# A change to a kernel

A Trainium2 kernel in Tile. Each change is traced through the code before it is run; then its result is given, and at the end why.

## The inputs

From the reference program:

~~~python
D_MODEL = 1024
BATCH = 1
SEQ = 1024
DEPTH = 2
DEC_BATCH = 1
DEC_SEQ = 32
PAST_LEN = 1024
CHUNK = 64
N_EVEN = (DEPTH + 1) // 2
N_ODD = DEPTH // 2
POOL_GROUPS = 4
POOL_WINDOWS = (2, 4, 8, 16)
POOL_WIDTH = D_MODEL // 2
POOL_GROUP_DIM = POOL_WIDTH // POOL_GROUPS
POOL_HIST = max(POOL_WINDOWS) - 1
ATT_WIDTH = D_MODEL // 2
ATT_HEADS = 8
ATT_HEAD_DIM = ATT_WIDTH // ATT_HEADS
LEFT_CHUNKS = 8
BAND = LEFT_CHUNKS * CHUNK
REL_CLIP = 128
ML_WIDTH = D_MODEL
ML_HEADS = 4
ML_HEAD_DIM = ML_WIDTH // ML_HEADS
EVEN_IN = 2 * POOL_WIDTH + 4 * ATT_WIDTH
ODD_IN = 5 * ML_WIDTH + 2 * ML_HEADS
RMS_EPS = 1e-6
LN_EPS = 1e-6
kernel_name = "chunk_pool_band_mlstm_stream"
_drawn_inputs = setup_inputs
def setup_inputs(seed: int = 0) -> dict:
    key = jax.random.key(seed)
    ks = jax.random.split(key, 20)
    nrm = jax.random.normal
    f32 = jnp.float32
    cache_rows = min(BAND, PAST_LEN)
    b_i = 0.1 * nrm(ks[16], (N_ODD, ML_HEADS), f32)
    b_f = jnp.linspace(3.0, 6.0, ML_HEADS, dtype=f32)[None, :] + 0.1 * nrm(ks[17], (N_ODD, ML_HEADS), f32)
    return {
        "x_prompt": nrm(ks[0], (BATCH, SEQ, D_MODEL), f32),
        "x_sample": nrm(ks[1], (DEC_BATCH, DEC_SEQ, D_MODEL), f32),
        "cache_pool": nrm(ks[2], (N_EVEN, DEC_BATCH, POOL_HIST, POOL_WIDTH), f32),
        "cache_k": nrm(ks[3], (N_EVEN, DEC_BATCH, cache_rows, ATT_HEADS, ATT_HEAD_DIM), f32),
        "cache_v": nrm(ks[4], (N_EVEN, DEC_BATCH, cache_rows, ATT_HEADS, ATT_HEAD_DIM), f32),
        "state_C": 0.05 * nrm(ks[5], (N_ODD, DEC_BATCH, ML_HEADS, ML_HEAD_DIM, ML_HEAD_DIM), f32),
        "state_n": 0.5 * jnp.abs(nrm(ks[6], (N_ODD, DEC_BATCH, ML_HEADS, ML_HEAD_DIM), f32)),
        "state_m": nrm(ks[7], (N_ODD, DEC_BATCH, ML_HEADS), f32),
        "norm_pre": 1.0 + 0.05 * nrm(ks[8], (DEPTH, D_MODEL), f32),
        "norm_post": 1.0 + 0.05 * nrm(ks[9], (DEPTH, D_MODEL), f32),
        "w_in_even": nrm(ks[10], (N_EVEN, D_MODEL, EVEN_IN), f32) * D_MODEL ** -0.5,
        "w_pool_mix": nrm(ks[11], (N_EVEN, POOL_GROUPS, POOL_GROUP_DIM, POOL_GROUP_DIM), f32) * POOL_GROUP_DIM ** -0.5,
        "pool_scale": 1.0 + 0.1 * nrm(ks[12], (N_EVEN, POOL_WIDTH), f32),
        "rel_bias": 0.5 * nrm(ks[13], (N_EVEN, ATT_HEADS, 2 * REL_CLIP + 1), f32),
        "w_out_even": nrm(ks[14], (N_EVEN, POOL_WIDTH + ATT_WIDTH, D_MODEL), f32) * (POOL_WIDTH + ATT_WIDTH) ** -0.5,
        "w_in_odd": nrm(ks[15], (N_ODD, D_MODEL, ODD_IN), f32) * D_MODEL ** -0.5,
        "b_gate_odd": jnp.concatenate([b_i, b_f], axis=-1),
        "mlstm_norm": 1.0 + 0.05 * nrm(ks[18], (N_ODD, ML_WIDTH), f32),
        "w_out_odd": nrm(ks[19], (N_ODD, ML_WIDTH, D_MODEL), f32) * ML_WIDTH ** -0.5,
    }
def setup_inputs(seed=0):
    import zlib
    import numpy as np
    out = dict(_drawn_inputs(seed))
    spreads = {}
    factors = {}
    for name, (base, spread) in spreads.items():
        noise = np.random.default_rng([zlib.crc32(name.encode()), seed]).standard_normal(out[name].shape)
        drawn = base * np.exp(spread * noise) if base else spread * noise
        out[name] = __import__('jax').numpy.asarray(drawn.astype(out[name].dtype))
    for name, factor in factors.items():
        out[name] = (out[name] * factor).astype(out[name].dtype)
    return out
~~~

## The kernel

This version passes the check below. Parts that the changes do not touch are left out, as marked.

~~~python
import concourse.bass as bass
import concourse.tile as tile
from concourse import bass_isa, mybir
from concourse.masks import make_identity
F32 = mybir.dt.float32
F32R = mybir.dt.float32r
AF = mybir.ActivationFunctionType
ALU = mybir.AluOpType
PSUM = bass.MemoryType.PSUM
DRAM = bass.MemoryType.DRAM
SEQ = 1024
DEC = 32
T = SEQ + DEC
GR = [(0, 384), (384, 384), (768, 288)]
NEG = -3.0e38
NPAIR = 4
NH1 = 4
NCH = 9
def clen(c):
    return 128 if c < 8 else DEC
class Net:
    def __init__(self, tc, io):
        self.tc = tc
        self.nc = tc.nc
        self.io = io
    def consts(self):
        nc, io = self.nc, self.io
        cp = self.cp
        self.vec = cp.tile([128, 48], F32, name="vec")
        nc.sync.dma_start(out=self.vec, in_=io["vec"])
        self.g_pre = [self.vec[:, 0:8], self.vec[:, 8:16]]
        self.g_post = [self.vec[:, 16:24], self.vec[:, 24:32]]
        self.gain = self.vec[:, 32:40]
        self.scale = self.vec[:, 40:44]
        self.bgate = self.vec[:, 44:45]
    def consts2(self):
        nc, io, cp = self.nc, self.io, self.cp
        self.ident = cp.tile([128, 128], F32, name="ident")
        make_identity(nc, self.ident)
        self.ones = cp.tile([128, 128], F32, name="ones")
        nc.gpsimd.memset(self.ones, 1.0)
        self.mhalf = cp.tile([128, NCH], F32, name="mhalf")
        nc.gpsimd.memset(self.mhalf, -0.5)
        self.hscale = cp.tile([128, 4], F32, name="hscale")
        nc.vector.tensor_scalar(out=self.hscale, in0=self.scale, scalar1=0.5, scalar2=None, op0=ALU.mult)
        self.qgain = cp.tile([128, 8], F32, name="qgain")
        nc.vector.tensor_scalar(out=self.qgain, in0=self.gain, scalar1=0.25, scalar2=None, op0=ALU.mult)
        self.tri = cp.tile([128, 128], F32, name="tri")
        nc.gpsimd.memset(self.tri, 1.0)
        self.causal(self.tri, 128)
    def causal(self, t, n):
        self.nc.gpsimd.affine_select(out=t, in_=t, compare_op=ALU.is_ge, fill=0.0, base=0, pattern=[[1, n]],
                                     channel_multiplier=-1)
    def load_w(self, src, keep=None, eng=None, parts=False):
        nc = self.nc
        eng = eng or nc.vector
        if keep is None:
            wh = self.wp.tile([128, 8, 128], F32R, name="wh")
            wl = self.wp.tile([128, 8, 128], F32R, name="wl")
        else:
            wh = self.lp.tile([128, 8, 128], F32R, name=f"wh{keep}")
            wl = self.lp.tile([128, 8, 128], F32R, name=f"wl{keep}")
        def part(i):
            k = slice(4 * i, 4 * i + 4)
            wr = self.wp.tile([128, 4, 128], F32, name="wr", bufs=2)
            nc.sync.dma_start(out=wr, in_=src[:, k])
            nc.scalar.copy(out=wh[:, k], in_=wr)
            eng.tensor_tensor(out=wl[:, k], in0=wr, in1=wh[:, k].bitcast(F32), op=ALU.subtract)
        if parts:
            return (wh, wl), [lambda: part(0), lambda: part(1)]
        part(0)
        part(1)
        return wh, wl
    def mm3(self, p, w, x, ks, first, last):
        nc = self.nc
        wh, wl = w
        xh, xl = x
        for i, k in enumerate(ks):
            nc.tensor.matmul(out=p, lhsT=wl[:, k], rhs=xh[:, k], start=first and i == 0, stop=False)
            nc.tensor.matmul(out=p, lhsT=wh[:, k], rhs=xl[:, k], start=False, stop=False)
            nc.tensor.matmul(out=p, lhsT=wh[:, k], rhs=xh[:, k], start=False, stop=last and i == len(ks) - 1)
    def dense(self, w, xs, evac, groups=(0, 1, 2)):
        for gi in groups:
            s, n = GR[gi]
            p = self.pd.tile([128, 512], F32, name="pd")
            self.mm3(p[:, :n], w, xs[gi], range(8), True, True)
            evac(gi, s, n, p)
    def later(self, take, xs, make, after=None):
        box = {}
        def step(gi):
            if gi == 0:
                box["w"] = take()
                box["ev"] = make()
            self.dense(box["w"], xs, box["ev"], (gi,))
            if gi == 2 and after is not None:
                after()
        self.fills += [lambda gi=gi: step(gi) for gi in range(3)]
    def fill(self, n=1):
        for _ in range(n):
            if self.fills:
                self.fills.pop(0)()
    def fill_all(self):
        self.fill(len(self.fills))
    def new_x(self, gi):
        n = GR[gi][1]
        xh = self.xp.tile([128, 8, n], F32R, name=f"xh{gi}")
        xl = self.xp.tile([128, 8, n], F32R, name=f"xl{gi}")
        return xh, xl
    def rnorm(self, acc, n, out, col=None):
        nc = self.nc
        p = self.pn.tile([128, 512], F32, name="pm")
        nf, rem = n // 128, n % 128
        nq = nf + (rem > 0)
        for c in range(nq):
            L = min(128, n - 128 * c)
            nc.tensor.matmul(out=p[:L, 400 + c:401 + c], lhsT=acc[:, 128 * c:128 * c + L], rhs=self.ones[:, 0:1], start=True, stop=True)
        ms = self.tp.tile([128, 4], F32, name="rn_a", bufs=2)
        y = self.tp.tile([128, 4], F32, name="rn_b", bufs=2) if col is None else col
        u = self.tp.tile([128, 4], F32, name="rn_c", bufs=2)
        if rem:
            nc.vector.memset(ms, 1.0)
            nc.vector.tensor_scalar(out=ms[:rem, nf:nq], in0=p[:rem, 400 + nf:400 + nq], scalar1=1.0 / 1024, scalar2=1e-6,
                                    op0=ALU.mult, op1=ALU.add)
        nc.vector.tensor_scalar(out=ms[:, :nf], in0=p[:, 400:400 + nf], scalar1=1.0 / 1024, scalar2=1e-6, op0=ALU.mult, op1=ALU.add)
        self.rsqrt(y[:, :nq], ms[:, :nq], u[:, :nq])
        for c in range(nq):
            L = min(128, n - 128 * c)
            nc.tensor.matmul(out=p[:, 128 * c:128 * c + L], lhsT=y[:L, c:c + 1].to_broadcast([L, 128]), rhs=self.ident[:L, :L],
                             start=True, stop=True)
        nc.scalar.copy(out=out, in_=p[:, :n])
    def rsqrt(self, y, x, u):
        nc = self.nc
        nc.gpsimd.tensor_tensor(out=y, in0=x, in1=self.mhalf[:, 0:x.shape[1]], op=ALU.pow)
        nc.vector.tensor_tensor(out=u, in0=y, in1=y, op=ALU.mult)
        nc.vector.scalar_tensor_tensor(out=u, in0=u, scalar=-0.5, in1=x, op0=ALU.mult, op1=ALU.mult)
        nc.vector.scalar_tensor_tensor(out=y, in0=u, scalar=1.5, in1=y, op0=ALU.add, op1=ALU.mult)
    def sumsq(self, acc, src, n, first):
        nc = self.nc
        if first:
            nc.scalar.activation(out=acc, in_=src, func=AF.Square)
        else:
            t = self.tp.tile([128, 384], F32, name="sqt", bufs=2)
            nc.scalar.activation(out=t[:, :n], in_=src, func=AF.Square)
            nc.gpsimd.tensor_tensor(out=acc, in0=acc, in1=t[:, :n], op=ALU.add)
    def split_x(self, x, k, src, g, eng=None):
        nc = self.nc
        eng = eng or nc.vector
        xh, xl = x
        if g is None:
            nc.scalar.copy(out=xh[:, k], in_=src)
            eng.tensor_tensor(out=xl[:, k], in0=src, in1=xh[:, k].bitcast(F32), op=ALU.subtract)
        else:
            nc.scalar.mul(out=xh[:, k], in_=src, mul=g[:, k:k + 1])
            nc.vector.scalar_tensor_tensor(out=xl[:, k], in0=src, scalar=g[:, k:k + 1], in1=xh[:, k].bitcast(F32),
                                           op0=ALU.mult, op1=ALU.subtract)
    def load_x0(self, gi, xs, between=()):
        nc = self.nc
        s, n = GR[gi]
        xv = self.io["x"].rearrange("(k p) t -> p k t", p=128)
        x = self.new_x(gi)
        xs[gi] = x
        acc = self.tp.tile([128, 384], F32, name="acc", bufs=2)
        raws = []
        between = list(between)
        for k2 in range(0, 8, 2):
            xr = self.lp.tile([128, 2, 384], F32, name="st", bufs=4)
            if between:
                for k in (k2, k2 + 1):
                    nc.sync.dma_start(out=xr[:, k - k2, :n], in_=xv[:, k, s:s + n])
                    self.split_x(x, k, xr[:, k - k2, :n], self.g_pre[0])
                    if between:
                        between.pop(0)()
            else:
                nc.sync.dma_start(out=xr[:, :, :n], in_=xv[:, k2:k2 + 2, s:s + n])
                for k in (k2, k2 + 1):
                    self.split_x(x, k, xr[:, k - k2, :n], self.g_pre[0])
            raws.append(xr)
        for k in range(8):
            self.sumsq(acc[:, :n], raws[k // 2][:, k % 2, :n], n, k == 0)
        return acc
    def bias_table(self):
        nc, io = self.nc, self.io
        ext = self.dr.tile([8, 384], F32, name="ext")
        e = self.lq.tile([8, 384], F32, name="rg", bufs=1)
        nc.sync.dma_start(out=e[:, 0:257], in_=io["rel"])
        nc.vector.tensor_copy(out=e[:, 257:384], in_=e[:, 256:257].to_broadcast([8, 127]))
        nc.sync.dma_start(out=ext, in_=e)
        self.ext = self.dr.tile([8, 128, 384], F32, name="extr")
        for h in range(8):
            nc.sync.dma_start(out=self.ext[h], in_=ext[h:h + 1, :].to_broadcast([128, 384]))
        self.far = self.cp.tile([128, 8], F32, name="far")
        nc.sync.dma_start(out=self.far, in_=io["far"].to_broadcast([128, 8]))
    def row(self):
        return self.la.tile([128, T], F32, name="row", bufs=2)
    def scaled(self, dst, sc=None):
        nc, r = self.nc, self.r0
        def ev(gi, s, n, p):
            if sc is None:
                nc.vector.tensor_tensor(out=dst[:, s:s + n], in0=p[:, :n], in1=r[:, s:s + n], op=ALU.mult)
            else:
                nc.vector.scalar_tensor_tensor(out=dst[:, s:s + n], in0=p[:, :n], scalar=sc, in1=r[:, s:s + n],
                                               op0=ALU.mult, op1=ALU.mult)
        return ev
    def gated(self, dst):
        nc, r = self.nc, self.r0
        def ev(gi, s, n, p):
            d = dst[:, s:s + n]
            nc.vector.tensor_tensor(out=d, in0=p[:, :n], in1=r[:, s:s + n], op=ALU.mult)
            th = self.tp.tile([128, 384], F32, name="th", bufs=2)
            nc.scalar.activation(out=th[:, :n], in_=d, func=AF.Tanh, scale=0.5)
            nc.vector.scalar_tensor_tensor(out=d, in0=th[:, :n], scalar=1.0, in1=d, op0=ALU.add, op1=ALU.mult)
        return ev
    def v_tokens(self, vT, pr):
        nc, io = self.nc, self.io
        vt = self.lp.tile([128, 13, 192], F32, name="vt", bufs=1)
        nc.gpsimd.memset(vt[:, :, 64:128], 2.0)
        cv = io["cv"].rearrange("(b p) c -> p b c", p=128)
        for e in range(2):
            c0 = pr * 128 + e * 64
            nc.sync.dma_start(out=vt[:, 9:13, e * 128:e * 128 + 64], in_=cv[:, :, c0:c0 + 64])
        v4 = vt.rearrange("p b (t c) -> p b t c", c=64)
        for b0 in (0, 4, 8):
            p = self.pm.tile([128, 512], F32, name="pm")
            for b in range(b0, min(b0 + 4, NCH)):
                L = clen(b)
                q = p[:L, (b - b0) * 128:(b - b0) * 128 + 128]
                nc.tensor.transpose(q, vT[:, 128 * b:128 * b + L], self.ident)
                nc.scalar.mul(out=v4[:L, b, 0::2, :], in_=q.rearrange("p (t c) -> p t c", c=64), mul=self.rcol[:L, b:b + 1])
        for e in range(2):
            c0 = pr * 128 + e * 64
            cs = slice(e * 128, e * 128 + 64)
            nc.sync.dma_start(out=io["vo"][0:512, c0:c0 + 64].rearrange("(b p) c -> p b c", p=128), in_=vt[:, 4:8, cs])
            nc.sync.dma_start(out=io["vo"][512:544, c0:c0 + 64], in_=vt[:DEC, 8, cs])
        return vt
    def stacked(self, src, nm):
        nc = self.nc
        res = []
        for e in range(2):
            t = self.lp.tile([128, SEQ], F32R, name=f"{nm}{e}", bufs=1)
            hi = slice(64 * e, 64 * e + 64)
            lo = slice(64 - 64 * e, 128 - 64 * e)
            nc.scalar.copy(out=t[hi], in_=src[hi, :SEQ])
            nc.vector.tensor_tensor(out=t[lo], in0=src[hi, :SEQ], in1=t[hi].bitcast(F32), op=ALU.subtract)
            res.append(t)
        return res
    def swapped(self, src, nm):
        nc = self.nc
        res = []
        for e in range(2):
            t = self.lp.tile([128, SEQ], F32R, name=f"{nm}{e}", bufs=1)
            nc.scalar.copy(out=t[0:64], in_=src[e][64:128].bitcast(F32))
            nc.vector.tensor_copy(out=t[64:128], in_=src[e][0:64].bitcast(F32))
            res.append(t)
        return res
    def att_s(self, pr, e, hf, Q, KA, KB, B):
# ... lines 256 to 260 left out
        tiles = []
        banks = (((0,), (1, 3), (2,)),) if hf == 0 else (((0, 2), (3,), (1,)), ((4,), (5, 7), (6,)))
        for group in banks:
            st = self.lp.tile([128, 1280], F32, name="st", bufs=4)
            tiles.append((st, [j for js in group for j in js]))
            off = 0
            for js in group:
                p = self.ps.tile([128, 512], F32, name="ps")
                w = 0
                fars = []
                for j in js:
                    a, b = max(128 * j, q0), min(128 * j + 640, q1)
                    n = b - a
                    dst = st[:, off + w:off + w + n]
                    place[j] = (dst, a, b)
                    ks = slice(128 * j, 128 * j + 128)
                    nc.tensor.matmul(out=p[:, w:w + n], lhsT=KB[e][:, ks], rhs=Q[e][:, a:b], start=True, stop=False)
                    nc.tensor.matmul(out=p[:, w:w + n], lhsT=KA[e][:, ks], rhs=Q[e][:, a:b], start=False, stop=True)
                    ra = a - 128 * j
                    m = min(max(256 - ra, 0), n)
                    if m > 0:
                        nc.vector.tensor_tensor(out=dst[:, :m], in0=p[:, w:w + m], in1=B[:, e, ra:ra + m], op=ALU.add)
                    if m < n:
                        if fars and fars[-1][1] == w + m:
                            fars[-1][1] = w + n
                        else:
                            fars.append([w + m, w + n])
                    w += n
                for a, b in fars:
                    nc.scalar.activation(out=st[:, off + a:off + b], in_=p[:, a:b], func=AF.Identity, bias=far)
                for j in js:
                    dst, a, b = place[j]
                    if b - 128 * j == 640:
                        nc.gpsimd.memset(dst[0:64, b - a - 64:b - a], NEG)
                off += w
        mx = self.lp.tile([128, 512], F32, name="mx", bufs=2)
        if hf == 0:
            nc.vector.tensor_copy(out=mx[:, 0:128], in_=place[0][0][:, 0:128])
            nc.vector.tensor_tensor(out=mx[:, 128:512], in0=place[0][0][:, 128:512], in1=place[1][0], op=ALU.max)
            rest = [2, 3]
        else:
            nc.vector.tensor_tensor(out=mx, in0=place[3][0], in1=place[4][0], op=ALU.max)
            rest = [2, 1, 0, 5, 6, 7]
        for j in rest:
            dst, a, b = place[j]
            nc.vector.tensor_tensor(out=mx[:, a - q0:b - q0], in0=mx[:, a - q0:b - q0], in1=dst, op=ALU.max)
        mb = self.lp.tile([128, 512], F32, name="mb", bufs=1)
        nc.gpsimd.partition_all_reduce(mb, mx, 128, bass_isa.ReduceOp.max)
        for st, js in tiles:
            for j in js:
                dst, a, b = place[j]
                nc.vector.tensor_tensor(out=dst, in0=dst, in1=mb[:, a - q0:b - q0], op=ALU.subtract)
            nc.scalar.activation(out=st, in_=st, func=AF.Exp)
        return place
    def att_pv(self, e, hf, place, vt, od):
        nc = self.nc
        q0 = 512 * hf
        pv = self.pv.tile([128, 512], F32, name="pv")
        order = [0, 1, 2, 3] if hf == 0 else [3, 2, 1, 0, 4, 5, 6, 7]
        for i, j in enumerate(order):
            dst, a, b = place[j]
            nc.tensor.matmul(out=pv[:, a - q0:b - q0], lhsT=vt[:, j, 64 * e:64 * e + 128], rhs=dst,
                             start=(i == 0), stop=(i == len(order) - 1))
        self.att_take(e, pv, *od, 512)
    def att_take(self, e, pv, o, d, n):
        nc = self.nc
        own, other = slice(64 * e, 64 * e + 64), slice(64 - 64 * e, 128 - 64 * e)
        nc.scalar.copy(out=o[own, :n], in_=pv[own, :n])
        nc.scalar.copy(out=d[own, :n], in_=pv[other, :n])
    def att_new(self):
        o = self.lq.tile([128, 512], F32, name="ro", bufs=1)
        d = self.lq.tile([128, 512], F32, name="rg", bufs=1)
        return o, d
    def att_out(self, pr, od, q0, q1, gate):
        nc = self.nc
        n = q1 - q0
        o, d = od
        nc.gpsimd.tensor_tensor(out=o[:, :n], in0=o[:, :n], in1=gate[:, q0:q1], op=ALU.mult)
        nc.vector.reciprocal(out=d[:, :n], in_=d[:, :n])
        nc.vector.tensor_tensor(out=o[:, :n], in0=o[:, :n], in1=d[:, :n], op=ALU.mult)
        r0 = 512 + 128 * pr
        nc.sync.dma_start(out=self.mix[r0:r0 + 128, q0:q1], in_=o[:, :n])
    def att_sample(self, pr, qT, kT, vt, B, gate):
        nc, io = self.nc, self.io
        ck = self.lp.tile([128, 512], F32, name="ck", bufs=1)
        nc.sync.dma_start(out=ck, in_=io["ckT"][128 * pr:128 * pr + 128, :])
        qd = self.lp.tile([128, 2, DEC], F32, name="qd", bufs=1)
        nc.gpsimd.memset(qd, 0.0)
        kn = self.lp.tile([128, DEC], F32, name="kn", bufs=1)
        nc.vector.tensor_copy(out=kn, in_=kT[:, SEQ:T])
        for e in range(2):
            nc.vector.tensor_copy(out=qd[64 * e:64 * e + 64, e], in_=qT[64 * e:64 * e + 64, SEQ:T])
        def rest():
            p = self.ps.tile([128, 512], F32, name="ps")
            p5 = p[:, 0:320].rearrange("p (b e t) -> p b e t", b=5, e=2)
            for b in range(4):
                nc.tensor.matmul(out=p5[:, b], lhsT=ck[:, 128 * b:128 * b + 128], rhs=qd, start=True, stop=True)
            nc.tensor.matmul(out=p5[:DEC, 4], lhsT=kn, rhs=qd, start=True, stop=True)
            ss = self.lp.tile([128, 5, 2, DEC], F32, name="ss", bufs=1)
            nc.gpsimd.memset(ss[:, 4], NEG)
# ... lines 361 to 365 left out
            m = self.lp.tile([128, 2, DEC], F32, name="sm", bufs=1)
            mb = self.lp.tile([128, 2, DEC], F32, name="smb", bufs=1)
# ... lines 368 to 373 left out
            for e in range(2):
                pv = self.pv.tile([128, 512], F32, name="pv")
                for b in range(5):
                    kn_ = 128 if b < 4 else DEC
                    blk = 9 + b if b < 4 else 8
                    nc.tensor.matmul(out=pv[:, :DEC], lhsT=vt[:kn_, blk, 64 * e:64 * e + 128], rhs=ss[:kn_, b, e],
                                     start=(b == 0), stop=(b == 4))
                self.att_take(e, pv, *od, DEC)
            self.att_out(pr, od, SEQ, T, gate)
        return rest
    def pool_sums(self, g, u):
        nc, io = self.nc, self.io
        w = 2 << g
        L = 15 + SEQ + 15 + DEC
        tmp = self.la.tile([128, 2, L], F32, name="qT", bufs=1)
# ... lines 389 to 392 left out
        while sh < w:
            dst = tmp[:, i % 2]
            lo += sh
            nc.gpsimd.tensor_tensor(out=dst[:, lo:L], in0=src[:, lo:L], in1=src[:, lo - sh:L - sh], op=ALU.add)
            src = dst
            sh *= 2
            i += 1
        nc.vector.tensor_tensor(out=src[:, 15:15 + w - 1], in0=src[:, 15:15 + w - 1], in1=self.cnt[:, g, :w - 1], op=ALU.mult)
        for a, n in ((15, SEQ), (30 + SEQ, DEC)):
            nc.vector.scalar_tensor_tensor(out=u[:, a:a + n], in0=src[:, a:a + n], scalar=1.0 / w, in1=u[:, a:a + n],
                                           op0=ALU.mult, op1=ALU.subtract)
    def pool_mix(self, g, u, gate):
        nc, io = self.nc, self.io
        wm = self.lq.tile([128, 128], F32, name="wm", bufs=1)
        nc.sync.dma_start(out=wm, in_=io["wmix"][g])
        for s, n in GR:
            p = self.pm.tile([128, 512], F32, name="pm")
            for a, b in ((s, min(s + n, SEQ)), (max(s, SEQ), s + n)):
                if a < b:
                    o = 15 if a < SEQ else 30
                    nc.tensor.matmul(out=p[:, a - s:b - s], lhsT=wm, rhs=u[:, o + a:o + b], start=True, stop=True)
            mo = gate[:, s:s + n]
            nc.vector.scalar_tensor_tensor(out=mo, in0=p[:, :n], scalar=self.hscale[:, g:g + 1], in1=mo, op0=ALU.mult, op1=ALU.mult)
            if g != 0:
                nc.sync.dma_start(out=self.mix[128 * g:128 * g + 128, s:s + n], in_=mo)
    def layer0(self):
        nc, io, tc = self.nc, self.io, self.tc
        w0 = io["w0"]
        U, Qc, Kc, Vc, GP, GA = 0, 4, 8, 12, 16, 20
        seq = [Vc, Qc, Kc, GA, U + 3, GP + 3, Vc + 1, Qc + 1, Kc + 1, GA + 1, U + 2, GP + 2, Vc + 2, Qc + 2, Kc + 2, GA + 2,
               U + 1, Vc + 3, Qc + 3, Kc + 3, GA + 3, GP + 1, U, GP]
        self.weng = nc.gpsimd
        w, parts = self.load_w(w0[seq[0]], parts=True)
        self.wq = [w]
        nxt = [1]
        def take(want):
            assert seq[nxt[0] - 1] == want
            if nxt[0] < len(seq):
                self.wq.append(self.load_w(w0[seq[nxt[0]]], None, self.weng))
            nxt[0] += 1
            return self.wq.pop(0)
        xs = {}
        accs = [self.load_x0(0, xs, [parts[0], lambda: None, lambda: None, parts[1]])]
        self.consts2()
        self.r0 = self.tp.tile([128, T], F32, name="r", bufs=1)
        self.rcol = self.cp.tile([128, NCH], F32, name="rcol")
        for gi in range(3):
            s, n = GR[gi]
            if gi:
                accs.append(self.load_x0(gi, xs))
            self.rnorm(accs[gi][:, :n], n, self.r0[:, s:s + n], self.rcol[:, 3 * gi:3 * gi + 3])
        self.bias_table()
        self.mix = self.dr.tile([1024, T], F32, name="mix")
        self.cnt = self.cp.tile([128, 4, 15], F32, name="cnt")
        for g in range(4):
            w = 2 << g
            for t in range(w - 1):
                nc.gpsimd.memset(self.cnt[:, g, t:t + 1], float(w) / (t + 1))
        self.fills = []
        rows = {}
        pools = {}
        def do_v(pr):
            def make():
                v = rows["v", pr] = self.row()
                def ev(gi, s, n, p):
                    nc.scalar.copy(out=v[:, s:s + n], in_=p[:, :n])
                return ev
            self.later(lambda: take(Vc + pr), xs, make)
        def do_q(pr):
            def make():
                rows["q", pr] = self.row()
                return self.scaled(rows["q", pr], 0.125)
            self.later(lambda: take(Qc + pr), xs, make)
        def do_u(g):
            c0 = 128 * g
            def make():
                u = self.lq.tile([128, 15 + SEQ + 15 + DEC], F32, name="u", bufs=1)
                pools["u", g] = u
                nc.gpsimd.memset(u[:, 0:15], 0.0)
                nc.sync.dma_start(out=u[:, 15 + SEQ:30 + SEQ], in_=io["cpT"][c0:c0 + 128])
                def ev(gi, s, n, p):
                    for a, b in ((s, min(s + n, SEQ)), (max(s, SEQ), s + n)):
                        if a < b:
                            o = 15 if a < SEQ else 30
                            nc.vector.tensor_tensor(out=u[:, o + a:o + b], in0=p[:, a - s:b - s], in1=self.r0[:, a:b], op=ALU.mult)
                return ev
            def after():
                u = pools["u", g]
                nc.sync.dma_start(out=io["uo"][c0:c0 + 128, 0], in_=u[:, SEQ:15 + SEQ])
                nc.sync.dma_start(out=io["uo"][c0:c0 + 128, 1], in_=u[:, 30 + SEQ + 17:30 + SEQ + 32])
                self.pool_sums(g, u)
            self.later(lambda: take(U + g), xs, make, after)
        def do_gp(g):
            def make():
                pools["gp", g] = self.lq.tile([128, T], F32, name="gp", bufs=1)
                return self.gated(pools["gp", g])
            self.later(lambda: take(GP + g), xs, make, lambda: self.pool_mix(g, pools["u", g], pools["gp", g]))
        for pr in range(NPAIR):
            if pr == 0:
                do_v(0)
                do_q(0)
            self.fill_all()
            vt = self.v_tokens(rows["v", pr], pr)
            qT = rows["q", pr]
            Q = self.stacked(qT, "qa")
            kT = self.row()
            self.dense(take(Kc + pr), xs, self.scaled(kT))
            nc.sync.dma_start(out=io["ko"][128 * pr:128 * pr + 128], in_=kT[:, 512:T])
            KA = self.stacked(kT, "ka")
            KB = self.swapped(KA, "kb")
            B = self.lp.tile([128, 2, 256], F32, name="B", bufs=1)
# ... lines 504 to 507 left out
            gate = self.lp.tile([128, T], F32, name="ga", bufs=1)
            samp = self.att_sample(pr, qT, kT, vt, B, gate)
            self.dense(take(GA + pr), xs, self.gated(gate))
            if pr < 2:
                do_u(3 - pr)
                do_gp(3 - pr)
                do_v(pr + 1)
                do_q(pr + 1)
            elif pr == 2:
                do_u(1)
                do_v(3)
                do_q(3)
            else:
                do_gp(1)
                do_u(0)
                do_gp(0)
            def S(e, hf):
                return self.att_s(pr, e, hf, Q, KA, KB, B)
# ... lines 526 to 542 left out
    def out_proj(self, wsrc, gpost, late, resid, finish, ytiles=(), nx0=4, nopen=2):
        nc = self.nc
        mv = self.mix.rearrange("(k p) t -> p k t", p=128)
        early = [k for k in range(8) if k not in late]
        steps = []
        ws = []
        ytiles = list(ytiles)
        for gi in range(3):
            s, n = GR[gi]
            x = self.new_x(gi)
            for k in early + list(late):
                if k in late:
                    src = late[k][:, s:s + n]
                else:
                    xr = self.tp.tile([128, 384], F32, name="xr", bufs=2)
                    nc.sync.dma_start(out=xr[:, :n], in_=mv[:, k, s:s + n])
                    src = xr[:, :n]
                self.split_x(x, k, src, None, nc.gpsimd if gi < 2 and k % 2 == 0 else None)
            acc = self.tp.tile([128, 384], F32, name="acc", bufs=2)
            ys = []
            def evac(m, p):
                if gi == 0 and ytiles:
                    y = ytiles.pop(0)
                else:
                    y = self.lp.tile([128, 384], F32, name="y", bufs=11)
                ys.append(y)
                nc.scalar.mul(out=y[:, :n], in_=p, mul=gpost[:, m:m + 1])
                self.sumsq(acc[:, :n], p, n, m == 0)
            batches = [list(range(nopen))] + [[m] for m in range(nopen, 8)] if gi == 0 else [[m] for m in range(8)]
            for ms in batches:
                opened = []
                for m in ms:
                    if gi == 0:
                        ws.append(self.load_w(wsrc[m], None if m < 2 else m))
                    w = ws[m]
                    p = self.pd.tile([128, 512], F32, name="pd")[:, :n]
                    self.mm3(p, w, x, early, True, False)
                    opened.append((m, w, p))
                for m, w, p in opened:
                    self.mm3(p, w, x, list(late), False, True)
                    evac(m, p)
                for _ in range(2):
                    if steps:
                        steps.pop(0)()
            while steps:
                steps.pop(0)()
            r = self.lp.tile([128, 384], F32, name="rp", bufs=1)
            def one(k, gi=gi, s=s, n=n, ys=ys, acc=acc, r=r):
                if k == 0:
                    self.rnorm(acc[:, :n], n, r[:, :n])
                y = ys[k][:, :n]
                x0 = self.lp.tile([128, 384], F32, name="x0", bufs=nx0)
                nc.sync.dma_start(out=x0[:, :n], in_=resid[128 * k:128 * k + 128, s:s + n])
                nc.vector.tensor_tensor(out=y, in0=y, in1=r[:, :n], op=ALU.mult)
                nc.vector.tensor_tensor(out=y, in0=y, in1=x0[:, :n], op=ALU.add)
                finish(gi, k, y)
            steps = [lambda k=k, one=one: one(k) for k in range(8)]
        return steps
    def gate_weights(self):
        nc, wp = self.nc, self.wp
        wr = wp.tile([128, 8, 64], F32, name="wr", bufs=2)
        nc.sync.dma_start(out=wr, in_=self.io["w1g"])
        wh = wp.tile([128, 8, 128], F32R, name="wh")
        nc.scalar.copy(out=wh[:, :, 0:64], in_=wr)
        nc.vector.tensor_tensor(out=wh[:, :, 64:128], in0=wr, in1=wh[:, :, 0:64].bitcast(F32), op=ALU.subtract)
        return wh
    def gate_rows(self, xs, wh, gr, gis):
        nc, io, lp = self.nc, self.io, self.lp
        for gi in gis:
            s, n = GR[gi]
            xh, xl = xs[gi]
            p = self.pd.tile([128, 512], F32, name="pd")
            for k in range(8):
                nc.tensor.matmul(out=p[:, :n], lhsT=wh[:, k], rhs=xl[:, k], start=(k == 0), stop=False)
                nc.tensor.matmul(out=p[:, :n], lhsT=wh[:, k], rhs=xh[:, k], start=False, stop=(k == 7))
            d = gr[:, s:s + n]
            nc.scalar.copy(out=d, in_=p[64:128, :n])
            nc.vector.tensor_tensor(out=d, in0=p[0:64, :n], in1=d, op=ALU.add)
            nc.vector.tensor_tensor(out=d, in0=d, in1=self.r0[0:64, s:s + n], op=ALU.mult)
            nc.vector.tensor_scalar(out=d, in0=d, scalar1=self.bgate[0:64], scalar2=None, op0=ALU.add)
    def gates(self, gr):
        nc, io, lp = self.nc, self.io, self.lp
        p = self.pm.tile([128, 512], F32, name="pm")
        for c in range(NCH):
            L = clen(c)
            nc.tensor.transpose(p[:L, 36 * c:36 * c + 36], gr[0:36, 128 * c:128 * c + L], self.ident[0:36, 0:36])
        gt = lp.tile([128, NCH, 36], F32, name="gt", bufs=1)
# ... lines 630 to 633 left out
        def small(nm, bufs=1):
            return lp.tile([128, NCH, 4], F32, name=nm, bufs=bufs)
# ... lines 636 to 648 left out
        p = self.pm.tile([128, 512], F32, name="pm")
# ... lines 650 to 653 left out
        bl = lp.tile([4, NCH], F32, name="g_bl", bufs=1)
        crow = self.la.tile([4, T], F32, name="row", bufs=2)
        for c0, c1 in ((0, 4), (4, 8), (8, 9)):
            p = self.pm.tile([128, 512], F32, name="pm")
            w = 0
            for c in range(c0, c1):
                L = clen(c)
# ... lines 661 to 663 left out
        p = self.pm.tile([128, 512], F32, name="pm")
        for c in range(NCH):
            L = clen(c)
            nc.tensor.matmul(out=p[0:4, c:c + 1], lhsT=lf[:L, c], rhs=self.ones[:L, 0:1], start=True, stop=True)
        nc.vector.tensor_copy(out=bl, in_=p[0:4, 0:NCH])
        mst = lp.tile([4, 1], F32, name="g_m0", bufs=1)
        nc.sync.dma_start(out=mst, in_=io["stm"])
        dl = lp.tile([4, T], F32, name="go", bufs=1)
# ... lines 672 to 674 left out
        M = lp.tile([4, T], F32, name="gz", bufs=2)
# ... lines 676 to 678 left out
        mp = lp.tile([4, NCH], F32, name="g_mp", bufs=1)
        mo = lp.tile([4, 2], F32, name="g_mo", bufs=1)
# ... lines 681 to 686 left out
        ar = lp.tile([4, T], F32, name="Ab", bufs=1)
# ... lines 688 to 692 left out
        self.mdr = self.dr.tile([4, 2, T], F32, name="mdr")
        nc.sync.dma_start(out=self.mdr[:, 0], in_=M)
        nc.sync.dma_start(out=self.mdr[:, 1], in_=ar)
        p = self.pm.tile([128, 512], F32, name="pm")
        for c in range(NCH):
            L = clen(c)
# ... lines 699 to 705 left out
    def tokens(self, src, dst, off):
        nc = self.nc
        for c0 in (0, 4):
            p = self.pm.tile([128, 512], F32, name="pm")
            for c in range(4):
                nc.tensor.transpose(p[:, 128 * c:128 * c + 128], src[:, 128 * (c0 + c):128 * (c0 + c) + 128], self.ident)
            nc.scalar.copy(out=dst[:, c0:c0 + 4, off:off + 128], in_=p.rearrange("p (c d) -> p c d", d=128))
        p = self.pm.tile([128, 512], F32, name="pm")
        nc.tensor.transpose(p[:DEC, 0:128], src[:, SEQ:T], self.ident)
        nc.scalar.copy(out=dst[:DEC, 8, off:off + 128], in_=p[:DEC, 0:128])
    def head_qkv(self, h, take, xs, first=None):
        nc, lp = self.nc, self.lp
        qT = first or self.la.tile([128, 2, T], F32, name="qT", bufs=1)
# ... lines 719 to 721 left out
        kT = lp.tile([128, 2, T], F32, name="kT", bufs=1)
        K = lp.tile([128, NCH, 256], F32, name="K", bufs=1)
        V = lp.tile([128, NCH, 257], F32, name="V", bufs=1)
# ... lines 725 to 728 left out
        for d in range(2):
            vT = self.la.tile([128, T], F32, name="row", bufs=2)
# ... lines 731 to 733 left out
    def head_mix(self, h, qT, kT, K, V):
        nc, io, lp = self.nc, self.io, self.lp
        Mb = lp.tile([128, T], F32, name="Mb", bufs=1)
        Ab = lp.tile([128, T], F32, name="Ab", bufs=1)
        nc.sync.dma_start(out=Mb, in_=self.mdr[h:h + 1, 0].to_broadcast([128, T]))
        nc.sync.dma_start(out=Ab, in_=self.mdr[h:h + 1, 1].to_broadcast([128, T]))
        num = lp.tile([128, NCH, 257], F32, name="num", bufs=1)
        nc.gpsimd.memset(num[:, 8], 0.0)
        st = lp.tile([128, NCH, 6], F32, name="bst", bufs=1)
        mv = lp.tile([128, NCH, 2], F32, name="bmv", bufs=1)
        C = None
        Cs = lp.tile([128, 2, 257], F32, name="Cs", bufs=1)
        nc.sync.dma_start(out=Cs, in_=io["stC"][h].rearrange("(d p) v -> p d v", p=128))
        for c in range(NCH):
            L = clen(c)
            t = slice(128 * c, 128 * c + L)
            if c == 8:
                C = Cs
            D = lp.tile([128, 128], F32, name="D", bufs=3)
            nc.scalar.activation(out=D[:L, :L], in_=Mb[:L, t], func=AF.Exp, scale=-1.0, bias=self.ct[:L, c, h:h + 1])
            self.causal(D[:L, :L], L)
            ps = self.ps.tile([128, 512], F32, name="ps")
            for d in range(2):
                nc.tensor.matmul(out=ps[:L, :L], lhsT=kT[:, d, t], rhs=qT[:, d, t], start=(d == 0), stop=(d == 1))
            S = lp.tile([128, 128], F32, name="S", bufs=2)
            nc.vector.tensor_tensor(out=S[:L, :L], in0=ps[:L, :L], in1=D[:L, :L], op=ALU.mult)
            pn = self.pv.tile([128, 512], F32, name="pv")
            nc.tensor.matmul(out=pn[:L, 0:257], lhsT=S[:L, :L], rhs=V[:L, c], start=True, stop=C is None)
            if C is not None:
                qa = lp.tile([128, 2, 128], F32, name="qa", bufs=2)
# ... lines 764 to 770 left out
            wV = lp.tile([128, 257], F32, name="wV", bufs=2)
            nc.scalar.mul(out=wV[:L], in_=V[:L, c], mul=D[:L, L - 1:L])
            Cn = lp.tile([128, 2, 257], F32, name="C", bufs=2)
            for d in range(2):
                pu = self.ps.tile([128, 512], F32, name="ps")
# ... lines 776 to 781 left out
            C = Cn
# ... lines 783 to 785 left out
        rec = lp.tile([128, NCH], F32, name="n_r", bufs=1)
        va = lp.tile([128, NCH], F32, name="n_v", bufs=1)
        y = lp.tile([128, NCH], F32, name="n_y", bufs=1)
        u = lp.tile([128, NCH], F32, name="n_u", bufs=1)
# ... lines 790 to 797 left out
        hT = lp.tile([128, 2, T], F32, name="hT", bufs=1)
        for c0 in range(0, NCH, 2):
            cs = range(c0, min(c0 + 2, NCH))
            p = self.pv.tile([128, 512], F32, name="pv")
            pr = p.rearrange("p (d t) -> p d t", d=2)
            w = 0
            for c in cs:
                L = clen(c)
                hn = lp.tile([128, 256], F32, name="hn", bufs=2)
# ... lines 807 to 814 left out
    def head_gate(self, h, take, xs, box):
        nc, lp, r = self.nc, self.lp, self.r0
        for d in range(2):
            def make_o(d=d):
                to = lp.tile([128, T], F32, name="go", bufs=1)
                box["o", d] = to
                def ev_o(gi, s, n, p):
                    v = to[:, s:s + n]
                    nc.vector.tensor_tensor(out=v, in0=p[:, :n], in1=r[:, s:s + n], op=ALU.mult)
                    nc.scalar.activation(out=v, in_=v, func=AF.Tanh, scale=0.5)
                return ev_o
            def make_z(d=d):
                if h == 3:
                    z = self.late[6 + d] = self.la.tile([128, T], F32, name="row", bufs=2)
                else:
                    z = lp.tile([128, T], F32, name="gz", bufs=2)
# ... lines 831 to 833 left out
                def ev_z(gi, s, n, p):
                    ev(gi, s, n, p)
                    g = slice(s, s + n)
                    nc.vector.scalar_tensor_tensor(out=z[:, g], in0=to[:, g], scalar=1.0, in1=z[:, g], op0=ALU.add, op1=ALU.mult)
# ... lines 838 to 855 left out
        seq = []
# ... lines 857 to 859 left out
        nxt = [0]
        def take():
            nxt[0] += 1
            return self.load_w(w1[seq[nxt[0] - 1]])
        self.fills = []
        self.late = {}
        xs, first = yield take
# ... lines 867 to 879 left out
    def run(self):
        tc, nc, io = self.tc, self.nc, self.io
        with tc.tile_pool(name="cp", bufs=1) as self.cp, tc.tile_pool(name="xp", bufs=1) as self.xp, \
                tc.tile_pool(name="wp", bufs=2) as self.wp, tc.tile_pool(name="tp", bufs=2) as self.tp, \
                tc.tile_pool(name="dr", bufs=1, space=DRAM) as self.dr, \
                tc.tile_pool(name="pd", bufs=3, space=PSUM) as self.pd, \
                tc.tile_pool(name="pm", bufs=1, space=PSUM) as self.pm:
# ... lines 887 to 889 left out
            x1d = self.dr.tile([1024, T], F32, name="x1d")
            accs = {}
            def fin0(gi, k, y):
                s, n = GR[gi]
                if k == 0:
                    x1[gi] = self.new_x(gi)
                    accs[gi] = self.tp.tile([128, 384], F32, name="acc", bufs=2)
                nc.sync.dma_start(out=x1d[128 * k:128 * k + 128, s:s + n], in_=y)
                self.split_x(x1[gi], k, y, self.g_pre[1])
                self.sumsq(accs[gi][:, :n], y, n, k == 0)
                if k == 7:
                    self.rnorm(accs[gi][:, :n], n, r1[:, s:s + n])
            def fin1(gi, k, y):
                s, n = GR[gi]
                nc.sync.dma_start(out=io["y"][128 * k:128 * k + 128, s:s + n], in_=y)
            with tc.tile_pool(name="la", bufs=1, reuse_waits="tile") as self.la:
                with tc.tile_pool(name="lq", bufs=1, reuse_waits="tile") as self.lq:
                    l0 = self.layer0()
                    with tc.tile_pool(name="lp0", bufs=1, reuse_waits="tile") as self.lp, tc.tile_pool(name="ps", bufs=3, reuse_waits="tile", space=PSUM) as self.ps, \
                            tc.tile_pool(name="pv", bufs=1, reuse_waits="tile", space=PSUM) as self.pv:
                        next(l0)
                    with tc.tile_pool(name="lp0b", bufs=1, reuse_waits="tile") as self.lp, tc.tile_pool(name="pn", bufs=2, reuse_waits="tile", space=PSUM) as self.pn:
                        next(l0)
                        r1 = self.tp.tile([128, T], F32, name="r", bufs=1)
                        yb = self.la.tile([128, 5, 384], F32, name="qT", bufs=1)
                        yc = self.lq.tile([128, 2, 384], F32, name="u", bufs=1)
# ... lines 916 to 920 left out
                        q0 = self.la.tile([128, 2, T], F32, name="qT", bufs=1)
# ... lines 922 to 929 left out
                with tc.tile_pool(name="lp1", bufs=1, reuse_waits="tile") as self.lp, tc.tile_pool(name="ps", bufs=2, reuse_waits="tile", space=PSUM) as self.ps, \
                        tc.tile_pool(name="pv", bufs=2, reuse_waits="tile", space=PSUM) as self.pv:
                    wg = self.gate_weights()
                    self.gr = self.la.tile([64, T], F32, name="row", bufs=2)
# ... lines 934 to 936 left out
                with tc.tile_pool(name="lp1b", bufs=1, reuse_waits="tile") as self.lp, tc.tile_pool(name="pn1", bufs=2, reuse_waits="tile", space=PSUM) as self.pn:
                    for f in self.out_proj(io["w1o"], self.g_post[1], self.late, x1d, fin1, (), 8, 3):
                        f()
def coltiles(w):
    import numpy as np
    k, n = w.shape
    return np.ascontiguousarray(w.reshape(8, 128, n // 128, 128).transpose(2, 1, 0, 3))
def cols(v):
    return v.reshape(-1, 128).T
# ... lines 946 to 964 left out
        "w0": coltiles(i["w_in_even"][0]), "w0o": coltiles(i["w_out_even"][0]),
# ... lines 966 to 973 left out
OUTS = {"y": (1024, T), "ko": (512, 544), "vo": (544, 512), "uo": (512, 2, 15), "Co": (2, 4, 256, 257), "mo": (4, 2)}
def gather(r):
    y = r["y"].T
    k, v, u, C, m = r["ko"].T, r["vo"], r["uo"], r["Co"], r["mo"]
    pool = u.transpose(1, 2, 0).reshape(2, 1, 1, 15, 512)
    Cm = C[:, :, :, 0:256].transpose(0, 1, 3, 2).reshape(2, 1, 1, 4, 256, 256)
    n = C[:, :, :, 256].reshape(2, 1, 1, 4, 256)
    mm = m.T.reshape(2, 1, 1, 4)
    return (y[None, :1024], y[None, 1024:], pool[0], k[:512].reshape(1, 1, 512, 8, 64), v[:512].reshape(1, 1, 512, 8, 64),
            Cm[0], n[0], mm[0], pool[1], k[512:].reshape(1, 1, 32, 8, 64), v[512:].reshape(1, 1, 32, 8, 64), Cm[1], n[1], mm[1])
def kernel(**inputs):
# ... lines 985 to 990 left out
    for name, a in arrays.items():
        io[name] = nc.dram_tensor(f"in_{name}", a.shape, mybir.dt.from_np(a.dtype), kind="ExternalInput").ap()
    for name, shape in OUTS.items():
        io[name] = nc.dram_tensor(f"out_{name}", shape, F32, kind="ExternalOutput").ap()
# ... lines 995 to 1000 left out
~~~

## The check

Each version is built for the chip and then run in the instruction-level simulator with its race detector on. The run must end, and the outputs must be finite and agree with the reference within bounds. A version can fail by a data race, a semaphore race, a deadlock, NaN or inf, wrong values, a read of memory that it has not written, or a refusal by the build. The simulator fills memory that was never written with NaN and refuses most reads of bytes that still belong to an earlier tile. Tile gives a tile its slot at its first write; tiles of one tag take their slots in the order in which the code first writes them, while other ready work may be reordered; a deadlock over slots is found when the kernel is built.

## Change 1, to the kernel above

~~~diff
--- before.py
+++ after.py
@@ -79,10 +79,10 @@
             nc.tensor.matmul(out=p, lhsT=wl[:, k], rhs=xh[:, k], start=first and i == 0, stop=False)
             nc.tensor.matmul(out=p, lhsT=wh[:, k], rhs=xl[:, k], start=False, stop=False)
             nc.tensor.matmul(out=p, lhsT=wh[:, k], rhs=xh[:, k], start=False, stop=last and i == len(ks) - 1)
-    def dense(self, w, xs, evac, groups=(0, 1, 2)):
+    def dense(self, w, xs, evac, groups=(0, 1, 2), pool=None):
         for gi in groups:
             s, n = GR[gi]
-            p = self.pd.tile([128, 512], F32, name="pd")
+            p = self.pd.tile([128, 512], F32, name="pd") if pool is None else pool.tile([128, 512], F32, name="ps")
             self.mm3(p[:, :n], w, xs[gi], range(8), True, True)
             evac(gi, s, n, p)
     def later(self, take, xs, make, after=None):
@@ -153,31 +153,27 @@
             nc.scalar.mul(out=xh[:, k], in_=src, mul=g[:, k:k + 1])
             nc.vector.scalar_tensor_tensor(out=xl[:, k], in0=src, scalar=g[:, k:k + 1], in1=xh[:, k].bitcast(F32),
                                            op0=ALU.mult, op1=ALU.subtract)
-    def load_x0(self, gi, xs, between=()):
-        nc = self.nc
+    def raw_x0(self, gi):
         s, n = GR[gi]
         xv = self.io["x"].rearrange("(k p) t -> p k t", p=128)
-        x = self.new_x(gi)
-        xs[gi] = x
-        acc = self.tp.tile([128, 384], F32, name="acc", bufs=2)
-        raws = []
-        between = list(between)
-        for k2 in range(0, 8, 2):
-            xr = self.lp.tile([128, 2, 384], F32, name="st", bufs=4)
-            if between:
-                for k in (k2, k2 + 1):
-                    nc.sync.dma_start(out=xr[:, k - k2, :n], in_=xv[:, k, s:s + n])
-                    self.split_x(x, k, xr[:, k - k2, :n], self.g_pre[0])
-                    if between:
-                        between.pop(0)()
-            else:
-                nc.sync.dma_start(out=xr[:, :, :n], in_=xv[:, k2:k2 + 2, s:s + n])
-                for k in (k2, k2 + 1):
-                    self.split_x(x, k, xr[:, k - k2, :n], self.g_pre[0])
-            raws.append(xr)
-        for k in range(8):
-            self.sumsq(acc[:, :n], raws[k // 2][:, k % 2, :n], n, k == 0)
-        return acc
+        if gi == 0:
+            bufs = [self.lp.tile([128, 1280], F32, name="st", bufs=4) for _ in range(4)]
+            cuts = [(0, 1), (1, 2), (2, 3), (3, 4), (4, 6), (6, 8)]
+        elif gi == 1:
+            bufs = [self.lp.tile([128, SEQ], F32R, name=nm, bufs=1).bitcast(F32) for nm in ("ka0", "ka1", "kb0", "kb1")]
+            cuts = [(0, 2), (2, 4), (4, 6), (6, 8)]
+        else:
+            t = self.la.tile([128, 2, T], F32, name="qT", bufs=1)
+            bufs = [t[:, 0], t[:, 1], self.lp.tile([128, T], F32, name="ga", bufs=1)]
+            cuts = [(0, 3), (3, 6), (6, 8)]
+        per = 3 if gi == 2 else 2
+        raws = [bufs[k // per][:, n * (k % per):n * (k % per) + n] for k in range(8)]
+        def load(i):
+            a, b = cuts[i]
+            o = n * (a % per)
+            dst = bufs[a // per][:, o:o + n * (b - a)].rearrange("p (k t) -> p k t", t=n)
+            self.nc.sync.dma_start(out=dst, in_=xv[:, a:b, s:s + n])
+        return raws, [lambda i=i: load(i) for i in range(len(cuts))], cuts
     def bias_table(self):
         nc, io = self.nc, self.io
         ext = self.dr.tile([8, 384], F32, name="ext")
@@ -192,6 +188,10 @@
         nc.sync.dma_start(out=self.far, in_=io["far"].to_broadcast([128, 8]))
     def row(self):
         return self.la.tile([128, T], F32, name="row", bufs=2)
+    def plain(self, dst):
+        def ev(gi, s, n, p):
+            self.nc.scalar.copy(out=dst[:, s:s + n], in_=p[:, :n])
+        return ev
     def scaled(self, dst, sc=None):
         nc, r = self.nc, self.r0
         def ev(gi, s, n, p):
@@ -422,25 +422,59 @@
         seq = [Vc, Qc, Kc, GA, U + 3, GP + 3, Vc + 1, Qc + 1, Kc + 1, GA + 1, U + 2, GP + 2, Vc + 2, Qc + 2, Kc + 2, GA + 2,
                U + 1, Vc + 3, Qc + 3, Kc + 3, GA + 3, GP + 1, U, GP]
         self.weng = nc.gpsimd
-        w, parts = self.load_w(w0[seq[0]], parts=True)
-        self.wq = [w]
-        nxt = [1]
+        wv, vparts = self.load_w(w0[seq[0]], parts=True)
+        wq, qparts = self.load_w(w0[seq[1]], parts=True)
+        self.wq = []
+        nxt = [2]
         def take(want):
-            assert seq[nxt[0] - 1] == want
+            assert seq[nxt[0]] == want
+            if not self.wq:
+                self.wq.append(self.load_w(w0[want], None, self.weng))
+            nxt[0] += 1
             if nxt[0] < len(seq):
                 self.wq.append(self.load_w(w0[seq[nxt[0]]], None, self.weng))
-            nxt[0] += 1
             return self.wq.pop(0)
-        xs = {}
-        accs = [self.load_x0(0, xs, [parts[0], lambda: None, lambda: None, parts[1]])]
-        self.consts2()
         self.r0 = self.tp.tile([128, T], F32, name="r", bufs=1)
         self.rcol = self.cp.tile([128, NCH], F32, name="rcol")
-        for gi in range(3):
+        xs = {}
+        raws = {}
+        def load(gi):
+            raws[gi], loads, cuts = self.raw_x0(gi)
+            xs[gi] = self.new_x(gi)
+            extra = {0: vparts[0], 1: qparts[0], 3: vparts[1], 4: qparts[1]} if gi == 0 else {}
+            for i, f in enumerate(loads):
+                f()
+                for k in range(*cuts[i]):
+                    self.split_x(xs[gi], k, raws[gi][k], self.g_pre[0])
+                if i in extra:
+                    extra[i]()
+        def norm(gi):
             s, n = GR[gi]
-            if gi:
-                accs.append(self.load_x0(gi, xs))
-            self.rnorm(accs[gi][:, :n], n, self.r0[:, s:s + n], self.rcol[:, 3 * gi:3 * gi + 3])
+            acc = self.tp.tile([128, 384], F32, name="acc", bufs=2)
+            for k in range(8):
+                self.sumsq(acc[:, :n], raws[gi][k], n, k == 0)
+            self.rnorm(acc[:, :n], n, self.r0[:, s:s + n], self.rcol[:, 3 * gi:3 * gi + 3])
+        vrow, qrow = self.row(), self.row()
+        evv, evq = self.plain(vrow), self.scaled(qrow, 0.125)
+        load(0)
+        s, n = GR[0]
+        pv = self.pd.tile([128, 512], F32, name="pd")
+        pq = self.ps.tile([128, 512], F32, name="ps")
+        for k in range(8):
+            self.mm3(pv[:, :n], wv, xs[0], [k], k == 0, k == 7)
+            self.mm3(pq[:, :n], wq, xs[0], [k], k == 0, k == 7)
+        evv(0, s, n, pv)
+        load(1)
+        self.consts2()
+        self.dense(wv, xs, evv, (1,))
+        norm(0)
+        evq(0, s, n, pq)
+        self.dense(wq, xs, evq, (1,), self.ps)
+        load(2)
+        norm(1)
+        norm(2)
+        self.dense(wv, xs, evv, (2,))
+        self.dense(wq, xs, evq, (2,), self.ps)
         self.bias_table()
         self.mix = self.dr.tile([1024, T], F32, name="mix")
         self.cnt = self.cp.tile([128, 4, 15], F32, name="cnt")
@@ -449,14 +483,12 @@
             for t in range(w - 1):
                 nc.gpsimd.memset(self.cnt[:, g, t:t + 1], float(w) / (t + 1))
         self.fills = []
-        rows = {}
+        rows = {("v", 0): vrow, ("q", 0): qrow}
         pools = {}
         def do_v(pr):
             def make():
-                v = rows["v", pr] = self.row()
-                def ev(gi, s, n, p):
-                    nc.scalar.copy(out=v[:, s:s + n], in_=p[:, :n])
-                return ev
+                rows["v", pr] = self.row()
+                return self.plain(rows["v", pr])
             self.later(lambda: take(Vc + pr), xs, make)
         def do_q(pr):
             def make():
@@ -488,9 +520,6 @@
                 return self.gated(pools["gp", g])
             self.later(lambda: take(GP + g), xs, make, lambda: self.pool_mix(g, pools["u", g], pools["gp", g]))
         for pr in range(NPAIR):
-            if pr == 0:
-                do_v(0)
-                do_q(0)
             self.fill_all()
             vt = self.v_tokens(rows["v", pr], pr)
             qT = rows["q", pr]
~~~

### Trace

1. The diff, hunk by hunk.
 - `dense` gains `pool=None`; with a pool it takes a tile named "ps" from it.
 - `load_x0` becomes `raw_x0`. It places raw x in borrowed tags: four `st` buffers, `ka0/ka1/kb0/kb1`, then `qT` and `ga`. It returns views, loaders and cuts.
 - `plain(dst)` is new: a ScalarE copy evacuation.
 - The start of `layer0` is rewritten. `wv` and `wq` are both loaded in parts, `take` is re-indexed from 2, `load` and `norm` are separate, and V and Q of pair 0 are computed inside the load phase.
 - `rows` starts with `vrow` and `qrow`, and `do_v` uses `plain`.
 - The `pr == 0` calls of `do_v(0)` and `do_q(0)` go.

2. Do the raw buffers hold what is cut from them?
 - Group 0 has n = 384 and per = 2, so 768 columns of 1280.
 - Its cuts are (0,1), (1,2), (2,3), (3,4), (4,6), (6,8). For cut (2,3) the buffer is 1 and o = 0. For (6,8) the buffer is 3, o = 0, width 768.
 - Group 1 uses 768 of 1024 columns in each of four buffers.
 - Group 2 has n = 288 and per = 3, so 864 of T = 1056. Its last cut (6,8) fills 576 columns of `ga`.
 - No cut straddles a buffer, and each `raws[k]` view starts at `n * (k % per)`, the same offset the loader uses. Indices are sound.

3. Is the DMA into a F32R tile a cast? The buffers are `.bitcast(F32)` and x is drawn as f32, so source and destination dtypes agree. The Trainium skill's DMA page ties only casting transfers to GpSimd. No cast occurs on the sync queue.

4. Weights and `take`.
 - `wh` and `wl` have two slots in `wp`; `wv` and `wq` take them in that order, since `vparts[0]` runs at i = 0 and `qparts[0]` at i = 1.
 - The second halves follow at i = 3 and i = 4. All four parts are traced before the first `mm3`.
 - First `take`: `seq[2]` is Kc, the list is empty, so Kc is loaded, `nxt` becomes 3, GA is queued and Kc is popped. The next `take` checks `seq[3]` = GA and queues `seq[4]`.
 - The last `take` has `nxt` = 24 = len(seq) after the increment and queues nothing.
 - At most two weight pairs are live, and the pair-0 users of `wv` and `wq` are all traced before the first `take`. No slot cycle shows.

5. PSUM.
 - `pv` comes from `self.pd` and `pq` from `self.ps`, so the two interleaved accumulation groups lie in different banks. `start` is set only at k = 0 and `stop` only at k = 7, so each group accumulates 24 matmuls.
 - `pq` stays held across `dense(wv, xs, evv, (1,))`, which takes another `pd` slot, and `norm(0)`. `pq` is one of three `ps` slots and is released by `evq(0, ...)`.
 - `self.ps` is opened before `next(l0)` starts the generator body. No tile waits for one traced behind it here.

6. Constants. `rnorm` needs `self.ones`, `self.ident` and `self.mhalf`. `self.consts2()` stands after `load(1)` and before `norm(0)`, so they are written first. `g_pre`, which `split_x` needs, belongs to `consts`, whose call is on left-out lines; the passing start already used it at the same point.

7. Does every reader of `self.r0` find its columns written? The tile is made by `self.r0 = self.tp.tile([128, T], ...)`. Its only writer is `rnorm`'s `nc.scalar.copy(out=out, in_=p[:, :n])`, called from `norm(gi)` with `self.r0[:, s:s + n]`. The readers here are the `scaled` evacuations, with `in1=r[:, s:s + n]`. In program order:
 - `load(0)`, the group 0 products, `evv(0, ...)`: `plain`, no read of `r0`.
 - `load(1)`, `consts2`, `dense(wv, xs, evv, (1,))`: no read of `r0`.
 - `norm(0)`: writes columns 0 to 383.
 - `evq(0, s, n, pq)`: reads columns 0 to 383, written. `s, n` are still `GR[0]`, since `norm` and `dense` have their own locals.
 - `self.dense(wq, xs, evq, (1,), self.ps)`: for gi = 1, s = 384 and n = 384, the evacuation runs `scalar_tensor_tensor(out=dst[:, 384:768], in0=p[:, :384], scalar=0.125, in1=r[:, 384:768], ...)`. Columns 384 to 767 have no writer so far.
 - `load(2)`.
 - `norm(1)`: writes columns 384 to 767, after that read.
 - `norm(2)`: writes columns 768 to 1055.
 - `dense(wq, xs, evq, (2,), self.ps)`: reads columns 768 to 1055, written.

8. Could the scheduler put `norm(1)` ahead of that evacuation? Dependencies follow program order. The read is traced before the write, so the write in `norm(1)` becomes a write after a read and must wait for the read. Reordering cannot supply the values.

9. Could the columns hold something earlier? The tag `r` has one buffer in `tp`, and this is its first tile; the second `r` tile (`r1`) comes after layer 0's attention. The pool was opened at the start of `run`, and nothing printed writes that slot before. The bytes were never written, so the simulator holds NaN there. The slot itself exists because `norm(0)` wrote the tile first, so no refusal for want of a slot precedes the read.

10. What follows the read? q of pair 0 for tokens 384 to 767 becomes NaN and `stacked(qT, "qa")` carries it into the scores. That is a consequence; the read is met earlier.

11. Remaining places.
 - `vrow` and `qrow` take the two `row` slots in write order, and `kT = self.row()` waits for `vrow`, whose last reader `v_tokens` is traced before.
 - `raws[2]` in `qT` and `ga` is last read in `norm(2)`, before `pool_sums` and the gate reuse those tags.
 - `acc` has two buffers and is used in turn. Nothing here fails earlier.

12. Weighing. One fault is found, and it is certain on every schedule: the Q evacuation of group 1 reads `r0[:, 384:768]` before `norm(1)` writes it. The forecast is a read of never-written memory. The same event could be reported as NaN, since the simulator fills such bytes with NaN, and that is the next most likely label.

Verdict before the run: it reads memory that it has not written, or goes out of bounds (chance of passing: 3 in 100).

### Result

The version read memory that it had not written, or went out of bounds.

~~~text
RuntimeError: Attempt to read data for sbuf tensor r_97 (id: 11) accessed memory that's uninitialized
~~~

## Trying a fix

Step 7 found this fault: the message's `r_97` fits the tile `self.r0` under tag `r`, whose columns 384 to 767 the group 1 Q evacuation reads before `norm(1)`. The repair traces that `dense` call after `norm(1)`; group 2 already follows `norm(2)`.

~~~diff
--- before.py
+++ after.py
@@ -470,7 +470,7 @@
         norm(0)
         evq(0, s, n, pq)
-        self.dense(wq, xs, evq, (1,), self.ps)
         load(2)
         norm(1)
+        self.dense(wq, xs, evq, (1,), self.ps)
         norm(2)
         self.dense(wv, xs, evv, (2,))
~~~

Each Q evacuation now follows the `norm` that writes its columns of `r0`, and dependencies keep that order. The move adds no tile and no bytes; `wq` is still used before the first `take`, and the two `row` tiles keep their write order. The remaining risk is a second fault hidden in the borrowed tags `ka0`, `qT` and `ga`, or in left-out lines, though the trace found none there. Chance of passing: 88 in 100.

The patched version passed the check.

The run confirms that tracing the group 1 Q `dense` after `norm(1)` cures the fault; the patched version was not run on a chip. No unneeded dependency is added, since that evacuation needs the columns anyway. It gives up part of the intended order: the group 1 Q products are now traced behind `load(2)` and `norm(1)`, although only their evacuation needs `r0`. No other place needs mending: group 2 already follows `norm(2)`.

## Why change 1 failed

Bytes that were never written may not be read by most instructions, this `scalar_tensor_tensor` among them. That rule comes from the check; which columns are written when comes from the code, and dependencies follow the traced order. Before the change, the loop over the three groups called `rnorm` for each of them before `fill_all` ran any Q evacuation, so all of `r0` was written first.

On a chip (not run) the q values of tokens 384 to 767 would be scaled by leftover SBUF bytes, so the results would be wrong.

The trace in hindsight. The forecast was right. Step 7 decided it by listing the writer and readers of `self.r0` in program order; step 8 ruled out a rescue by reordering, and step 9 ruled out earlier contents on the printed lines. The result settles the doubt between an uninitialised read and NaN: the read itself is refused. Step 6 rested on left-out lines for the call of `consts`. Step 3 is too narrow where it says that only casting transfers are tied to GpSimd: the same page of the Trainium skill ties accumulating transfers to it as well. Its conclusion stands, since these loads neither cast nor accumulate. The trace named no second fault, and the patched version showed none.

To carry over. When a change moves the products of several groups ahead of a per-group normalisation, list for each evacuation the column range of the scale row that it reads, and check that the call writing that range stands earlier in the code. The same check serves for any tile that is written in parts and read in parts.
